# A change to a kernel

A Trainium2 kernel in raw Bass. Each change is traced through the code before it is run; then its result is given, and at the end why.

## The inputs

From the reference program:

~~~python
D_MODEL = 1024
BATCH = 1
SEQ = 512
DEPTH = 2
HEAD_DIM = 64
GROUP_HEADS = 4
GROUP_WIDTH = GROUP_HEADS * HEAD_DIM
N_GROUPS = 4
MIX_WIDTH = N_GROUPS * GROUP_WIDTH
BLOCK = 128
NEG_INF = -1e30
FOX_H = GROUP_HEADS
FOX_BIAS_INIT = 3.0
MLA_H = GROUP_HEADS
MLA_Q_RANK = D_MODEL // 4
MLA_KV_RANK = D_MODEL // 8
MLA_NOPE = HEAD_DIM
MLA_ROPE = HEAD_DIM // 2
MLA_V = HEAD_DIM
ROPE_THETA = 10000.0
SB_H = GROUP_HEADS
SWA_H = GROUP_HEADS
SWA_KV_H = 2
WINDOW = 128
D_FF = ((8 * D_MODEL + 767) // 768) * 256
ALPHA = (2.0 * DEPTH) ** 0.25
BETA = (8.0 * DEPTH) ** -0.25
SPLIT_SIZES = (
    FOX_H * HEAD_DIM, FOX_H * HEAD_DIM, FOX_H * HEAD_DIM, FOX_H,
    MLA_Q_RANK, MLA_KV_RANK, MLA_ROPE,
    SB_H * HEAD_DIM, SB_H * HEAD_DIM, SB_H * HEAD_DIM,
    SWA_H * HEAD_DIM, SWA_KV_H * HEAD_DIM, SWA_KV_H * HEAD_DIM,
)
IN_WIDTH = sum(SPLIT_SIZES)
MIX_WIDTH_2 = D_MODEL
DA_WIDTH = MIX_WIDTH_2 // 2
SC_WIDTH = MIX_WIDTH_2 // 4
DA_HEAD_DIM = 64
Q_BLOCK = 128
def setup_inputs(seed=0):
    out = dict(first_inputs(seed))
    for name, value in second_inputs(seed + 1).items():
        if name != "x":
            out[name + "_2"] = value
    return out
def setup_inputs(seed=0):
    import zlib
    import numpy as np
    out = dict(_drawn_inputs(seed))
    spreads = {}
    factors = {'fox_b_f': 26.392,
     'mla_g_q': 8.0,
     'mla_g_kv': 4.183,
     'swa_sinks': 3.68,
     'mix_g': 2.832,
     'ffn1_norm_2': 4.28,
     'lam_k1_2': 5.857,
     'lam_k2_2': 8.0,
     'subln_gain_2': 20.45,
     'lru_conv_b_2': 13.626,
     'lru_ba_2': 170.939,
     'lru_bx_2': 64.0,
     'ffn2_norm_2': 6.345,
     'final_norm_2': 21.102,
     'mix_norm_2': 3.077,
     'lru_wa_2': 3.109}
    for name, (base, spread) in spreads.items():
        noise = np.random.default_rng([zlib.crc32(name.encode()), seed]).standard_normal(out[name].shape)
        drawn = base * np.exp(spread * noise) if base else spread * noise
        out[name] = __import__('jax').numpy.asarray(drawn.astype(out[name].dtype))
    for name, factor in factors.items():
        out[name] = (out[name] * factor).astype(out[name].dtype)
    return out
~~~

## The kernel

This version passes the check below. Parts that the changes do not touch are left out, as marked.

~~~python
from contextlib import ExitStack, contextmanager
import math
import numpy as np
import concourse.bass as bass
from concourse import mybir
F32 = mybir.dt.float32
F32R = mybir.dt.float32r
ALU = mybir.AluOpType
ACT = mybir.ActivationFunctionType
AX = mybir.AxisListType
P = 128
D = 1024
S = 512
DEPTH = 2
HD = 64
DC = D // P
TT = S // P
# ... lines 18 to 22 left out
BUCKETS = 32
# ... lines 24 to 33 left out
C2 = dict(ffn1=0, mix=8, ffn2=16, sc_w=24, lru_w=30, lru_b=38, ba=40, bx=42, lam=44, subln=46,
          final=47, lq1=55, lk1=56, lq2=57, lk2=58)
# ... lines 36 to 40 left out
HALVES = (slice(0, S // 2), slice(S // 2, S))
# ... lines 42 to 70 left out
    for key, begin, end in DIFF_FILLERS:
# ... lines 72 to 76 left out
    return next((key for key, _, end in DIFF_FILLERS if end == n), None)
# ... lines 78 to 89 left out
    for key, begin, end in FILLERS:
# ... lines 91 to 95 left out
    return next((key for key, _, end in FILLERS if end == n), None)
# ... lines 97 to 106 left out
class Counts:
# ... lines 108 to 118 left out
    def within(self, layer, l):
        kept, self.lap = self.lap, (layer, l)
        yield
        self.lap = kept
# ... lines 123 to 133 left out
    def __init__(self, counts, sem, name, credit=0):
        self.counts, self.sem, self.name, self.credit = counts, sem, name, credit
# ... lines 136 to 143 left out
        for key in mine:
# ... lines 145 to 147 left out
        self.counts.found[self.name] = self.events
# ... lines 149 to 152 left out
        if self.here(key) in known:
            return self.here(key)
        return key if key in known else next(k for k in ((layer, DEPTH - 1, key) for layer in LAYERS) if k in known)
    def done(self, key, n=1):
        key = self.here(key)
        assert key not in self.events, (self.name, key)
        self.total += n
        self.events[key] = [self.total, {}]
        self.open[-1].append(key)
        self.counts.found[self.name] = self.events
        return self.sem, n
    def number(self, key, rounds=None):
# ... lines 165 to 172 left out
    def after(self, key, rounds=None):
        return self.sem, self.number(key, rounds)
# ... lines 175 to 187 left out
def build(nc, t, known):
    counts = Counts(known)
    loop = counts.loop
    with ExitStack() as ctx:
        def sb(name, shape, dt=F32):
            return ctx.enter_context(nc.sbuf_tensor(name, shape, dt))
        def overlay(*entries):
            with ExitStack() as scope:
                return [scope.enter_context(nc.sbuf_tensor(*entry)) for entry in entries]
        counts.signals = []
        def signal(name, credit=0):
            s = Signal(counts, ctx.enter_context(nc.semaphore(name)), name, credit)
            counts.signals.append(s)
            return s
        resid = sb("resid", [P, DC, S])
# ... lines 203 to 205 left out
        ident = sb("ident", [P, P])
# ... lines 207 to 209 left out
        ones = sb("ones", [P, P])
        zero = sb("zero", [P, 2])
        par1 = sb("par1", [P, N1])
        par2 = sb("par2", [P, N2 + 2])
        small = sb("small", [P, 128])
        cum = sb("cum", [4, S])
        sb("to_line", [P, 8])
        scale_by, diag = overlay(("scale_by", [P, S], F32), ("diag", [P, 4 * TT, P], F32))
# ... lines 218 to 224 left out
        work = sb("work", [P, 4, S])
# ... lines 226 to 257 left out
        sb("place_of_h", [P, 2 * FC * S])
        bank_a = [ctx.enter_context(nc.psum_tensor(f"bank_a{i}", [P, S], F32)) for i in range(2)]
        bank_v = [ctx.enter_context(nc.psum_tensor(f"bank_v{i}", [P, S], F32)) for i in range(2)]
        bank_s = [ctx.enter_context(nc.psum_tensor(f"bank_s{i}", [P, S], F32)) for i in range(4)]
        stat_bank = bank_s[3]
        out_in_scores = bank_s[2]
        def factor_banks(s):
            return bank_s[1 + s], bank_s[0 if s else 3]
        def mix_row_bank(g):
            return bank_s[0] if g == 2 else bank_s[3]
        t5_dram = t["t5_rows"]
        def as_r(ap):
            return ap.bitcast(F32R)
        raw_in = [signal(f"raw_in{u}") for u in range(SLOTS)]
        const_in = signal("const_in")
        rel_in = signal("rel_in")
# ... lines 274 to 278 left out
        out_done = signal("out_done")
# ... lines 280 to 283 left out
        sums = signal("sums")
# ... lines 285 to 289 left out
        squared = signal("squared")
        rooted = signal("rooted")
        affine = signal("affine")
        gated = signal("gated")
        act_step = signal("act_step")
        v_read = signal("v_read", 2)
# ... lines 296 to 299 left out
        scaled = signal("scaled")
        diag_ready = signal("diag_ready")
# ... lines 302 to 304 left out
        added = signal("added")
        product = signal("product")
        dve_step = signal("dve_step")
        def row_bank(h):
            return bank_s[s_read.slot(("diff", 3, TT - 1, h % 2), 4)]
        def early_end_bank(c):
            return bank_s[s_read.slot(("diff", 3, TT - 2, c), 4)]
# ... lines 312 to 315 left out
        def _(sp):
            for c in range(0, DC, 2):
                sp.dma_start(resid[:, c, :], t["x"][:, c, :]).then_inc(*x_in[c].done("x", 16))
            with loop(sp, "stream", UNITS // SLOTS) as i:
                for u in range(SLOTS):
# ... lines 321 to 330 stand in the diff
            pool.memset(zero[:, :], 0.0).then_inc(*fills.done("zero"))
            pool.memset(ones[:, :], 1.0).then_inc(*fills.done("ones"))
            pool.wait_ge(*fills.after("ones"))
            with loop(pool, "stream", UNITS // SLOTS):
                for u in range(SLOTS):
                    pool.wait_ge(*raw_in[u].after("unit"))
                    pool.wait_ge(w_used.sem, w_split.before(("unit", u))[1])
                    pool.tensor_tensor(zero[:, 1:2], zero[:, 0:1], zero[:, 0:1], ALU.add)
# ... lines 339 to 343 left out
        def _(pe):
# ... lines 345 to 347 left out
            def v_bank(key):
                pe.wait_ge(*v_read.before(key))
                return bank_v[v_read.slot(key, 2)]
            def s_banks(keys):
                pe.wait_ge(*s_read.before(keys[-1]))
                return [bank_s[s_read.slot(key, 4)] for key in keys]
# ... lines 354 to 372 left out
            def is_split(tag):
                return lambda c: x_lo.after((tag, c))
# ... lines 375 to 393 left out
            def spread(tag, groups=1, diagonal=diag):
                for g in range(groups):
                    pe.wait_ge(*diag_ready.after((tag, g)))
                    pe.matmul(bank_s[g][:, :], ones[:, :], diagonal[:, g * TT:(g + 1) * TT, :], start=True, stop=True
                              ).then_inc(*sums.done((tag, "spread", g)))
            def square_sums(tag, wait=None, source=work[:, 2, :]):
                pe.wait_ge(*(wait or added.after((tag, DC - 1))))
                token_sums((tag, "sum"), source)
# ... lines 402 to 408 left out
            def ln_stats(tag, s):
# ... lines 410 to 416 left out
                for n, sources in enumerate((of_sums, of_squares)):
                    for _, ready in sources:
                        pe.wait_ge(*ready)
                    for t in range(2):
                        column = bank_s[0][:, 4 * s + 2 * n + t:4 * s + 2 * n + t + 1]
                        tile = slice((2 * s + t) * P, (2 * s + t + 1) * P)
                        for k, (source, _) in enumerate(sources):
                            mm = pe.matmul(column, source[:, tile], ones[:, 0:1], start=k == 0, stop=k == len(sources) - 1,
                                           skip_group_check=True)
                mm.then_inc(*sums.done((tag, "stats", s)))
            def ln_spread(tag, s):
                for n, name in enumerate(("rstd", "offset")):
                    pe.wait_ge(*(offset_ready.after((tag, s)) if n else diag_ready.after((tag, name, s))))
                    pe.matmul(factor_banks(s)[n][:, HALVES[1]], ones[:, :], work[:, 2 + s, HALVES[n]], start=True, stop=True,
                              skip_group_check=True).then_inc(*sums.done((tag, name, s)))
# ... lines 432 to 470 left out
            def project_halves(pairs, wait, lag, stats=None, spread_factors=None):
                units, banks = {}, {}
                for s, cut in enumerate(HALVES):
                    for n in range(DC + lag):
                        for p, pair in enumerate(pairs):
# ... lines 476 to 484 left out
                                         c == 0, c == DC - 1)
                                if s == 1 and c == DC - 1:
                                    mm.then_inc(*w_used.done(key))
                        if stats and s == 0 and n == 1:
# ... lines 489 to 494 stand in the diff
                    for s, cut in enumerate(halves):
                        key = (tag, "down", c, s) if len(halves) > 1 else (tag, "down", c)
                        b = v_bank(key)
                        for f in range(FC):
                            i = c * FC + f
                            if i % 8 == 0 and s == 0:
                                unit((tag, "wd", i // 8))
                            u = w_used.slot((tag, "wd", i // 8), SLOTS)
                            if c == 0 and f < 2 * done:
                                pe.wait_ge(*x_lo.after((tag, f"h{f // 2}", f % 2)))
                            elif c == 0:
                                pe.wait_ge(*x_lo.after((tag, "h", f % 2), f // 2 - done))
                            mm = mm3(b[:, cut], *w_tile(u, i % 8), h_hi[:, f, cut], h_lo[:, f, cut], f == 0, f == FC - 1)
                            if i % 8 == 7 and s == len(halves) - 1:
# ... lines 509 to 532 stand in the diff
                project((tag, "gate1", 0), a_bank)
                project((tag, "up1", 0), v_bank,
                        inside={4: lambda: square_sums("rms1", added.after(("first", DC - 1)), ln_sum[:, :])})
                project((tag, "gate1", 1), a_bank, inside={2: lambda: spread("rms1")})
                project((tag, "up1", 1), v_bank)
                ffn_rest(tag, 2)
                down(tag, None, 2)
            def late_half(tag, layer, l):
                def stats():
                    with counts.within(layer, l):
                        ln_stats(tag, 1)
                def spread_factors():
                    with counts.within(layer, l):
                        ln_spread(tag, 1)
                return stats, spread_factors
            def turn(key, source, n):
                pe.wait_ge(*probs_ready.after(key))
                b = a_bank(key)
                for j in range(n):
                    mm = pe.transpose(b[:, j * P:(j + 1) * P], source[:, j * P:(j + 1) * P], ident[:, :])
                mm.then_inc(*turned.done(key))
            heads = DIFF_ITEMS
            def half(n):
                return slice(n * HD, (n + 1) * HD)
# ... lines 557 to 571 left out
            def fox_scores(pair, i):
# ... lines 573 to 576 left out
                for h, b in pair:
                    pe.matmul(b[:, 0:n], aug_q[:, h, cut], aug_k[:, 0:n], start=False, stop=True, skip_group_check=True)
                    pe.matmul(b[:, i * P:n], ident_r[:, :], mask_r[:, :], start=False, stop=True,
                              skip_group_check=True).then_inc(*scores_ready.done(("fox", h, i)))
            def mla_scores(pair, i):
                n, cut = (i + 1) * P, slice(i * P, (i + 1) * P)
                for h, b in pair:
                    pe.matmul(b[:, 0:n], mla_q[0:96, h, cut], mla_k[0:96, h, 0:n], start=True, stop=True)
                    pe.matmul(b[:, i * P:n], ident_r[:, :], mask_r[:, :], start=False, stop=True,
                              skip_group_check=True).then_inc(*scores_ready.done(("mla", h, i)))
            def stick_scores(pair, i):
# ... lines 588 to 591 left out
                for h, b in pair:
                    pe.matmul(b[:, i * P:n], ident_r[:, :], strict_r[:, :], start=False, stop=True,
                              skip_group_check=True).then_inc(*scores_ready.done(("stick", h, i)))
# ... lines 595 to 677 left out
            def diff():
# ... lines 679 to 691 left out
                def head_values(h):
                    pe.wait_ge(*a_read.after(("diff", h, TT - 1)))
                    b = v_bank(("diff", "out", h))
                    for i in range(TT):
                        for j in range(i + 1):
                            mm = pe.matmul(b[:, i * P:(i + 1) * P], da_v[:, j, h * P:(h + 1) * P],
                                           probs2_t[:, h % 2, turned_at(i) + j, :], start=(j == 0), stop=(j == i),
                                           skip_group_check=True)
# ... lines 700 to 732 left out
                ready = {0: a_read.after(("v2", 2)), 1: v_read.after(("k2", 1)), 2: v_read.after(("k2", 2)),
# ... lines 734 to 780 left out
            rows = slice(0, BUCKETS + 1)
# ... lines 782 to 788 left out
            for l in counts.laps("layer1"):
# ... lines 790 to 805 left out
                for n in range(5):
                    b = v_bank(("uq", n))
                    rows = slice(0, 96 if n < 4 else P)
# ... lines 809 to 833 left out
            for l in counts.laps("layer2"):
# ... lines 835 to 840 left out
                square_sums("rms2")
                project(("lg", 1), a_bank)
                spread("rms2")
                pe.wait_ge(*dve_step.after("lam_products"))
                pe.matmul(stat_bank[:, 8:10], ones[0:HD, :], small[0:HD, 64:66], start=True, stop=True,
                          skip_group_check=True).then_inc(*sums.done("lam_sums"))
# ... lines 847 to 849 left out
                for c in range(2):
                    pe.wait_ge(*lru_in.after("lru_w"))
                    pe.wait_ge(*dve_step.after(("xr", c)))
                    for m, name in enumerate("ri"):
# ... lines 854 to 860 left out
                project(("k2", 0), v_bank)
                project_rows("v2", 4, S)
                project(("q2", 1), v_bank)
                pe.wait_ge(*v_read.after(("k2", 0)))
# ... lines 865 to 873 stand in the diff
                return bank_a[a_read.slot(key, 2)]
            def split_hi(tag, c, source, dest=xn_hi):
                act.activation(dest[:, c, :], source, ACT.Copy).then_inc(*x_hi.done((tag, c)))
            def split_hi_half(tag, c, s, source):
                act.activation(xn_hi[:, c, HALVES[s]], source, ACT.Copy).then_inc(*x_hi.done((tag, c, s)))
            def square(key, source, out):
                act.activation(out, source, ACT.Square).then_inc(*squared.done(key))
            def root(tag, groups):
                act.wait_ge(*dve_step.after((tag, "var")))
                act.activation(small[:, 16:16 + groups * TT], small[:, 0:groups * TT], ACT.Sqrt
                               ).then_inc(*rooted.done(tag))
            def copy_bank(key, ready, out, rows=slice(0, P), n=S, func=ACT.Copy, **kw):
                act.wait_ge(*ready.after(key))
                act.activation(out, a_bank(key)[rows, 0:n], func, **kw).then_inc(*a_read.done(key))
            def apply_norm(tag, groups, per, dest):
                for c in range(groups * per):
                    last = c % per == per - 1
                    act.wait_ge(*(scaled if last else value).after((tag, c)))
                    split_hi(tag, c, work[:, c % 4, :], dest)
            def group_square(tag):
                act.wait_ge(*v_read.after((tag, "out", 1)))
                for c in range(2):
                    square((tag, c), qmix[:, OUT_CHUNK[tag] + c, :], group_squares[:, c, :])
            def keep_sums(key, g):
                act.wait_ge(*sums.after((key, "sum")))
                act.activation(small[:, g * TT:(g + 1) * TT], a_bank(key)[:, 0:TT], ACT.Copy).then_inc(*a_read.done(key))
            def gained(tag, column, ready):
                for c in range(DC):
                    ready(c)
                    act.activation(xn_hi[:, c, :], resid[:, c, :], ACT.Copy, scale=par2[:, column + c:column + c + 1]
                                   ).then_inc(*x_hi.done((tag, c)))
# ... lines 905 to 910 stand in the diff
                    act.wait_ge(*(centered.after((tag, c)) if c < 2 else v_read.after(ln_key(tag, c, s))))
                    if c > 1 and (c, s) != (DC - 1, 1):
                        act.wait_ge(*added.after(ln_key(tag, max(c - 2, 1), s, tag, "squares")))
                    if (c, s) == (DC - 1, 1):
                        act.wait_ge(*sums.after((tag, "stats", 0)))
                    square(ln_key(tag, c, s, tag), resid[:, c, ln_cut(s)], ln_square[:, c % 2, ln_cut(s)])
                def factors(s):
                    act.wait_ge(*dve_step.after((tag, "var", s)))
                    act.activation(small[:, 16 * s + 8:16 * s + 10], small[:, 16 * s + 6:16 * s + 8], ACT.Sqrt
                                   ).then_inc(*rooted.done((tag, s)))
                    act.wait_ge(*dve_step.after((tag, "offset", s)))
                    for t in range(2):
                        ins = act.activation(work[:, 2 + s, (2 + t) * P:(3 + t) * P], ident[:, :], ACT.Copy,
                                             scale=small[:, 16 * s + 12 + t:16 * s + 13 + t])
                    ins.then_inc(*offset_ready.done((tag, s)))
                def apply(s, at):
                    cut = HALVES[s]
                    for c in range(DC):
                        gain, bias = par1[:, g + c:g + c + 1], par1[:, b + c:b + c + 1]
                        hi_gain, hi_bias = (small[:, 64 + c:65 + c], small[:, 72 + c:73 + c]) if last else (gain, bias)
                        act.wait_ge(*scaled.after((tag, c, s)))
                        act.activation(xn_hi[:, c, cut], resid[:, c, cut], ACT.Identity, scale=hi_gain, bias=hi_bias
                                       ).then_inc(*x_hi.done((tag, c, s)))
                        act.activation(resid[:, c, cut], resid[:, c, cut], ACT.Identity, scale=gain, bias=bias
# ... lines 935 to 937 left out
                act.activation(small[:, 30:31], ones[:, 0:1], ACT.Sqrt).then_inc(*act_step.done((tag, "root_table")))
# ... lines 939 to 944 left out
                if last:
                    act.wait_ge(*dve_step.after((tag, "gained")))
# ... lines 947 to 949 left out
            def ffn(tag):
                def hidden(k, at, gate, up, h):
                    act.wait_ge(*w_used.after((tag, gate, k)))
                    act.activation(work[:, k, :], a_bank((tag, gate, k))[:, :], ACT.Silu
                                   ).then_inc(*a_read.done((tag, gate, k)))
                    act.wait_ge(*v_read.after((tag, up, k)))
                    act.activation(h_hi[:, at, :], work[:, 2 + k:3 + k, :], ACT.Copy
                                   ).then_inc(*x_hi.done((tag, h, k)))
                for k in range(2):
                    hidden(k, slice(k, k + 1), "gate0", "up0", "h0")
                with loop(act, tag, FC // 2 - 1) as i:
                    for k in range(2):
                        hidden(k, bass.ds(i * 2 + (2 + k), 1), "gate", "up", "h")
# ... lines 963 to 1081 left out
            for l in counts.laps("layer1"):
# ... lines 1083 to 1110 left out
                for h in range(4):
                    for r, part in ((0, 2), (64, 3)):
                        ins = act.activation(aug_q[r:r + 4, h, :], work[0:4, part, :], ACT.Copy, scale=ident[0:4, h:h + 1])
# ... lines 1114 to 1143 left out
            for l in counts.laps("layer2"):
# ... lines 1145 to 1156 left out
                act.activation(t5_hi[:, :, :], t5, ACT.Copy).then_inc(*act_step.done("t5_hi"))
                lam = par2[:, C2["lam"]:C2["lam"] + 2]
                act.activation(small[:, 96:98], lam, ACT.Abs).then_inc(*act_step.done("lam_abs"))
                act.wait_ge(*act_step.after("lam_abs"))
                act.activation(small[:, 98:100], small[:, 96:98], ACT.Exp, scale=-1.0).then_inc(*act_step.done("lam_exp"))
                act.wait_ge(*sums.after("lam_sums"))
                act.activation(small[:, 66:68], stat_bank[:, 8:10], ACT.Exp).then_inc(*act_step.done("lam_sums"))
# ... lines 1164 to 1169 left out
                for c in range(2):
                    act.activation(lru_a[:, c, :], gate_r[:, c, :], ACT.Exp, scale=small[:, 104 + c:105 + c]
                                   ).then_inc(*act_step.done(("lru_a", c)))
                    act.activation(gate_r[:, c, :], gate_r[:, c, :], ACT.Tanh, scale=small[:, 102 + c:103 + c]
                                   ).then_inc(*act_step.done(("tanh", c)))
                for c in range(2):
                    act.wait_ge(*dve_step.after(("mult2", c)))
                    act.activation(gate_r[:, c, :], gate_r[:, c, :], ACT.Sqrt).then_inc(*act_step.done(("mult", c)))
# ... lines 1178 to 1189 left out
                def head_root(first, n):
                    cols = slice(first * TT, (first + n) * TT)
                    act.wait_ge(*dve_step.after(("headvar", first)))
                    act.activation(small[:, 16 + cols.start:16 + cols.stop], small[:, cols], ACT.Sqrt
                                   ).then_inc(*rooted.done(("head", first)))
# ... lines 1195 to 1219 left out
                head_root(3, 1)
                head_hi(3)
                gained("rms3", C2["ffn2"], lambda c: act.wait_ge(*end_kept(c)))
                act.wait_ge(*x_lo.after(("rms3", DC - 1)))
# ... lines 1224 to 1231 stand in the diff
                return bank_v[v_read.slot(key, 2)]
            def step(ins, key):
                ins.then_inc(*dve_step.done(key))
                dve.wait_ge(*dve_step.after(key))
# ... lines 1236 to 1239 left out
            def split_lo_half(tag, c, s):
                dve.wait_ge(*x_hi.after((tag, c, s)))
                dve.tensor_tensor(xn_lo[:, c, HALVES[s]], resid[:, c, HALVES[s]], xn_hi[:, c, HALVES[s]].bitcast(F32),
                                  ALU.subtract).then_inc(*x_lo.done((tag, c, s)))
            def diagonals(tag, groups, column, diagonal=diag):
                for g in range(groups):
                    for tile in range(TT):
                        j = g * TT + tile
                        ins = dve.tensor_scalar(diagonal[:, j, :], ident[:, :], small[:, column + j:column + j + 1],
                                                None, ALU.mult)
                    ins.then_inc(*diag_ready.done((tag, g)))
            def inverse_root(tag, groups, n, eps, source=stat_bank):
                dve.tensor_scalar(small[:, 0:groups * TT], source[:, 0:groups * TT], 1.0 / n, eps,
                                  ALU.mult, ALU.add).then_inc(*dve_step.done((tag, "var")))
                inverse(tag, groups)
            def add_pair(key, a, b):
                dve.tensor_tensor(a, a, b, ALU.add).then_inc(*added.done(key))
            def inverse(tag, groups, diagonal=diag):
                dve.wait_ge(*rooted.after(tag))
                step(dve.reciprocal(small[:, 0:groups * TT], small[:, 16:16 + groups * TT]), (tag, "rstd"))
                diagonals(tag, groups, 0, diagonal)
            def apply_norm(tag, groups, per, source, par, hi, lo):
                total = groups * per
                for c in range(total + 1):
                    if c < total:
                        g, last = c // per, c % per == per - 1
                        if c % per == 0:
                            dve.wait_ge(*sums.after((tag, "spread", g)))
                        if c >= 4:
                            dve.wait_ge(*x_lo.after((tag, c - 4)))
                        dve.scalar_tensor_tensor(out=work[:, c % 4, :], in0=source(c), scalar=par(c), in1=bank_s[g][:, :],
                                                 op0=ALU.mult, op1=ALU.mult
                                                 ).then_inc(*(scaled if last else value).done((tag, c)))
                    if c:
                        split_lo(tag, c - 1, work[:, (c - 1) % 4, :], hi, lo)
            def accumulate(tag, c, out, chunk, ready=None):
                if c:
                    if ready:
                        dve.wait_ge(*ready)
                    if c > 1:
                        dve.wait_ge(*added.after((tag, c - 1)))
                    dve.tensor_tensor(out, chunk(0) if c == 1 else out, chunk(c), ALU.add).then_inc(*added.done((tag, c)))
            def sum_squares(tag, c):
                accumulate(tag, c, work[:, 2, :], lambda c: work[:, c % 2, :], squared.after((tag, c)))
            def factor(tag):
                dve.wait_ge(*sums.after((tag, "sum")))
                inverse_root(tag, 1, D, 1e-6)
                dve.wait_ge(*sums.after((tag, "spread", 0)))
                step(dve.tensor_copy(scale_by[:, :], bank_s[0][:, :]), (tag, "factor"))
            def gained_lo(tag, column, c):
                dve.wait_ge(*x_hi.after((tag, c)))
                dve.scalar_tensor_tensor(out=xn_lo[:, c, :], in0=resid[:, c, :], scalar=par2[:, column + c:column + c + 1],
                                         in1=xn_hi[:, c, :].bitcast(F32), op0=ALU.mult, op1=ALU.subtract
                                         ).then_inc(*x_lo.done((tag, c)))
                sum_squares(tag, c)
            def times_factor(out, signalled, ready, source=None):
                dve.wait_ge(*ready)
                dve.tensor_tensor(out, out if source is None else source, scale_by[:, :], ALU.mult).then_inc(*signalled)
            def col(par, table, name, c=0):
                return par[:, table[name] + c:table[name] + c + 1]
            def norm_ln(tag, ready, last=False):
# ... lines 1301 to 1326 left out
                def factors(s):
                    mean, square, less, var, root, rstd, offset = (small[:, 16 * s + n:16 * s + n + 2]
# ... lines 1329 to 1335 left out
                    dve.tensor_tensor(var, square, less, ALU.add).then_inc(*dve_step.done((tag, "var", s)))
# ... lines 1337 to 1340 left out
                    for t in range(2):
                        ins = dve.tensor_scalar(work[:, 2 + s, t * P:(t + 1) * P], ident[:, :], rstd[:, t:t + 1], None, ALU.mult)
# ... lines 1343 to 1381 left out
                for c in range(2):
                    dve.tensor_tensor(resid[:, c, :], resid[:, c, :], ln_shift[:, :], ALU.add).then_inc(*centered.done((tag, c)))
# ... lines 1384 to 1401 left out
            def ffn(tag):
                def hidden(k, at, gate, up, h):
                    dve.wait_ge(*a_read.after((tag, gate, k)))
                    dve.wait_ge(*w_used.after((tag, up, k)))
                    dve.tensor_tensor(work[:, 2 + k, :], work[:, k, :], v_bank((tag, up, k))[:, :], ALU.mult
                                      ).then_inc(*v_read.done((tag, up, k)))
                    hidden_lo(tag, k, at, h)
                for k in range(2):
                    hidden(k, slice(k, k + 1), "gate0", "up0", "h0")
                with loop(dve, tag, FC // 2 - 1) as i:
                    for k in range(2):
                        hidden(k, bass.ds(i * 2 + (2 + k), 1), "gate", "up", "h")
# ... lines 1414 to 1417 left out
            def ffn_scaled(tag, stats, done=1):
# ... lines 1419 to 1432 left out
                for n in range(done):
                    for k in range(2):
                        hidden(k, slice(2 * n + k, 2 * n + k + 1), f"gate{n}", f"up{n}", f"h{n}")
# ... lines 1436 to 1438 left out
            def down_ready(tag, c):
                end = c * FC + FC - 1
                return w_used.after((tag, "wd", end // 8)) if end % 8 == 7 else sums.after((tag, "down", c))
            def down(tag, after_chunk):
                for c in range(DC):
                    key = (tag, "down", c)
                    dve.wait_ge(*down_ready(tag, c))
# ... lines 1446 to 1451 stand in the diff
            heads = [(h, i) for h in range(4) for i in range(TT)]
            def half(n):
                return slice(n * HD, (n + 1) * HD)
            def largest(n):
                tag, p, i = item_at(n)
                width = min(i + 1, 2) * P + 1 if tag == "swa" else (i + 1) * P
                for k, h in enumerate(PAIRS[tag][p]):
# ... lines 1459 to 1461 left out
                    dve.tensor_reduce(small[:, at:at + 1], bank_s[s_read.slot(key, 4)][:, 0:width], AX.X, ALU.max, negate=True
                                      ).then_inc(*row_max.done(key))
            def normalize(n):
# ... lines 1465 to 1469 left out
                step(dve.reciprocal(small[:, 96 + at:98 + at], small[:, 64 + at:66 + at]), (tag, p, i, "inverse"))
                for k, h in enumerate(heads_of):
# ... lines 1472 to 1534 left out
            def mix_diagonals(g, groups):
# ... lines 1536 to 1538 left out
                for x in range(g, g + groups):
                    for j in range(x * TT, (x + 1) * TT):
                        ins = dve.tensor_scalar(diag[:, j, :], ident[:, :], small[:, j:j + 1], None, ALU.mult)
                    ins.then_inc(*diag_ready.done(("mixrow", x)))
            def mix_apply_chunk(c):
# ... lines 1544 to 1549 left out
                ins = dve.scalar_tensor_tensor(out=work[:, c % 4, :], in0=qmix[:, c, :], scalar=col(par1, C1, "mix_g", c),
# ... lines 1551 to 1573 left out
            rows = slice(0, BUCKETS + 1)
# ... lines 1575 to 1677 left out
            for l in counts.laps("layer2"):
# ... lines 1679 to 1697 left out
                for c in range(2):
# ... lines 1699 to 1703 left out
                    for d in (1, 2, 3):
                        ins = dve.scalar_tensor_tensor(out=xr[:, c, d:S], in0=lru_x[:, c, 0:S - d], scalar=w(3 - d),
# ... lines 1706 to 1716 left out
                    step(dve.scalar_tensor_tensor(out=p, in0=p, scalar=1.0 / k, in1=s2, op0=ALU.add, op1=ALU.mult), ("sp", k))
# ... lines 1718 to 1782 left out
                def head_diagonals(first, n):
# ... lines 1784 to 1786 left out
                    for h in range(first, first + n):
                        for j in range(h * TT, (h + 1) * TT):
                            ins = dve.tensor_scalar(diag[:, j, :], ident[:, :], small[:, j:j + 1], None, ALU.mult)
                        ins.then_inc(*diag_ready.done(("headrow", h)))
# ... lines 1791 to 1798 left out
                dve.wait_ge(*act_step.after("t5_hi"))
# ... lines 1800 to 1809 left out
                for n in range(len(heads) + 1):
# ... lines 1811 to 1819 left out
                    if 1 <= n <= len(heads):
# ... lines 1821 to 1828 left out
                        dve.scalar_tensor_tensor(out=probs2[:, slot, 0:w], in0=probs2[:, slot + 1, 0:w],
                                                 scalar=small[:, 97 + k:98 + k], in1=probs2[:, slot, 0:w],
                                                 op0=ALU.mult, op1=ALU.add).then_inc(*probs_ready.done(("diff", h, i)))
# ... lines 1832 to 1849 left out
                for c in range(DC + 1):
                    if c < DC:
                        dve.wait_ge(*w_used.after(("wout", c)))
                        b = early_end_bank(c) if c < 2 else v_bank(("wout", c))
                        dve.tensor_tensor(resid[:, c, :], resid[:, c, :], b[:, :], ALU.add
                                          ).then_inc(*(end_read if c < 2 else v_read).done(("wout", c)))
                    if c:
# ... lines 1857 to 1867 stand in the diff
def _proj_units(w):
    return [_cols_unit(w[:, c:c + P]) for c in range(0, w.shape[1], P)]
def _row_units(w):
    per = UNIT // w.shape[1]
    return [w[n * per * P:(n + 1) * per * P].reshape(per, P, -1).transpose(1, 0, 2).reshape(P, UNIT)
            for n in range(DC // per)]
def _ffn_units(gate, up, down):
# ... lines 1875 to 1877 left out
    tiles = down.reshape(FC, P, DC, P).transpose(1, 2, 0, 3).reshape(P, FC, UNIT)
# ... lines 1879 to 1881 left out
def _units(a):
# ... lines 1883 to 1885 left out
    for l in range(DEPTH):
        w = a["w_in"][l]
        cut = dict(zip("fq fk fv fg cq ckv kr sq sk sv wq wk wv".split(), np.split(
            w, np.cumsum([256, 256, 256, 4, 256, 128, 32, 256, 256, 256, 256, 128]), axis=1)))
        first = np.zeros((D, P), np.float32)
# ... lines 1891 to 1906 left out
        rows = np.concatenate([cut["sv"], cut["wv"]], 1).reshape(DC, P, 384).transpose(1, 0, 2)
# ... lines 1908 to 1923 left out
def _parameters(a):
    pairs = [0, 2, 1, 3]
    par1 = np.zeros((DEPTH, P, N1), np.float32)
    par2 = np.zeros((DEPTH + 1, P, N2 + 2), np.float32)
# ... lines 1928 to 1958 left out
    par2[DEPTH] = par2[DEPTH - 1]
# ... lines 1960 to 1981 left out
    return dict(ident=np.eye(P, dtype=f32), mask=causal, strict=strict,
                bucket_of=bucket_of, rope=np.ascontiguousarray(rope), alibi=np.ascontiguousarray(alibi))
def arrays(inputs):
    a = {k: np.asarray(v) for k, v in inputs.items()}
    par1, par2, lru_w = _parameters(a)
# ... lines 1987 to 1989 left out
def program(nc, ins):
    t = {name: nc.dram_tensor(f"in_{name}", a.shape, F32, kind="ExternalInput").ap() for name, a in ins.items()}
    t["out"] = nc.dram_tensor("out_0", (P, DC, S), F32, kind="ExternalOutput").ap()
    rows = nc.dram_tensor("t5_rows", (8, P, T5W), F32, kind="Internal")
# ... lines 1994 to 1996 left out
def kernel(**inputs):
    from concourse import bacc
    from concourse.bass_utils import run_bass_kernel_spmd
    ins = arrays(inputs)
# ... lines 2001 to 2009 left out
~~~

## The check

Each version is built for the chip and then run in the instruction-level simulator with its race detector on. The run must end, and the outputs must be finite and agree with the reference within bounds. A version can fail by a data race, a semaphore race, a deadlock, NaN or inf, wrong values, a read of memory that it has not written, or a refusal by the build. The simulator fills memory that was never written with NaN and refuses most reads of bytes that still belong to an earlier tile.

## Change 1, to the kernel above

~~~diff
--- before.py
+++ after.py
@@ -321,10 +321,11 @@
                     sp.wait_ge(*w_split.before(("unit", u)))
                     sp.dma_start(raw[:, u, :], t["w_stream"][i, u]
                                  ).then_inc(*raw_in[u].done("unit", 16))
-            for c in range(0, DC, 2):
-                sp.wait_ge(*scaled.after(("final", c + 1)))
-                sp.dma_start(t["out"][:, c:c + 2, :], resid[:, c:c + 2, :]).then_inc(*out_done.done(("out", c), 16))
-            sp.wait_ge(*out_done.after(("out", DC - 2)))
+            for s, cut in enumerate(HALVES):
+                for c in range(0, DC, 2):
+                    sp.wait_ge(*scaled.after(("final", c + 1, s)))
+                    sp.dma_start(t["out"][:, c:c + 2, cut], resid[:, c:c + 2, cut]).then_inc(*out_done.done(("out", c, s), 16))
+            sp.wait_ge(*out_done.after(("out", DC - 2, 1)))
         @block.gpsimd
         def _(pool):
             pool.sem_inc(w_split.sem, SLOTS)
@@ -489,6 +490,19 @@
                             stats()
                         if spread_factors and s == 0 and n == 6:
                             spread_factors()
+            def final_sums(s, opened, closed):
+                for tile in range(TT):
+                    column, rows = stat_bank[:, tile:tile + 1], slice(tile * P, (tile + 1) * P)
+                    if tile // 2 in opened:
+                        pe.matmul(column, work[:, 2, rows], ones[:, 0:1], start=True, stop=False, skip_group_check=True)
+                    if tile // 2 in closed:
+                        mm = pe.matmul(column, work[:, (DC - 1) % 2, rows], ones[:, 0:1], start=False, stop=True,
+                                       skip_group_check=True)
+                mm.then_inc(*sums.done(("final", "sum", s)))
+            def final_spread(s):
+                pe.wait_ge(*diag_ready.after(("final", s)))
+                pe.matmul(bank_s[s][:, HALVES[0]], ones[:, :], diag[:, 2 * s:2 * s + 2, :], start=True, stop=True
+                          ).then_inc(*sums.done(("final", "spread", s)))
             def down(tag, norm=None, done=1):
                 for c in range(DC):
                     halves = HALVES if norm and c == DC - 1 else (slice(0, S),)
@@ -509,24 +523,30 @@
                                 mm.then_inc(*w_used.done((tag, "wd", i // 8)))
                             elif f == FC - 1:
                                 mm.then_inc(*sums.done(key))
-                            if s == 1 and f == 3:
+                            if s == 1 and f == 3 and norm != "final":
                                 ln_stats(norm, 0)
-                            if s == 1 and f == 14:
+                            if s == 1 and f == 14 and norm != "final":
                                 ln_spread(norm, 0)
-                    if norm and c == 2:
+                            if s == 1 and f == 4 and norm == "final":
+                                pe.wait_ge(*added.after(("final", DC - 2)))
+                                pe.wait_ge(*squared.after(("final", DC - 1, 0)))
+                                final_sums(0, (0, 1), (0,))
+                            if s == 1 and f == 12 and norm == "final":
+                                final_spread(0)
+                    if norm and norm != "final" and c == 2:
                         ln_shift_sum(norm)
             def ffn_rest(tag, done=1):
                 with loop(pe, tag, FC // 2 - done):
                     for k in range(2):
                         project((tag, "gate", k), a_bank)
                         project((tag, "up", k), v_bank)
-            def ffn(tag, split, stats):
+            def ffn(tag, split, stats, norm=None):
                 project((tag, "gate0", 0), a_bank, split)
                 project((tag, "up0", 0), v_bank, inside={3: lambda: square_sums(*stats)})
                 project((tag, "gate0", 1), a_bank, inside={2: lambda: spread(stats[0])})
                 project((tag, "up0", 1), v_bank)
                 ffn_rest(tag)
-                down(tag)
+                down(tag, norm)
             def ffn_halves(tag):
                 project_halves([[((tag, "gate0", k), a_bank), ((tag, "up0", k), v_bank)] for k in range(2)],
                                lambda c, s: x_lo.after(("ln2", c, s)), LN_LAG, *late_half("ln2", "layer1", DEPTH - 1))
@@ -865,9 +885,11 @@
                 pe.wait_ge(*v_read.after(("v2", 3)))
                 pe.wait_ge(*dve_step.after("t5_lo"))
                 diff()
-                ffn("ffn2", is_split("rms3"), ("rms3", None))
-            square_sums("final", added.after(("next", DC - 1)))
-            spread("final")
+                ffn("ffn2", is_split("rms3"), ("rms3", None), "final" if l == DEPTH - 1 else None)
+            with counts.within("layer2", DEPTH - 1):
+                pe.wait_ge(*squared.after(("final", DC - 1, 1)))
+                final_sums(1, (), (1,))
+                final_spread(1)
         @block.scalar
         def _(act):
             def a_bank(key):
@@ -905,6 +927,20 @@
                     if c >= 2:
                         act.wait_ge(*added.after((tag, max(c - 2, 1))))
                     square((tag, c), resid[:, c, :], work[:, c % 2, :])
+            def final_norm():
+                for c in range(DC - 1):
+                    act.wait_ge(*v_read.after(("ffn2", "down", c)))
+                    if c >= 2:
+                        act.wait_ge(*added.after(("final", max(c - 2, 1))))
+                    square(("final", c), resid[:, c, :], work[:, c % 2, :])
+                act.wait_ge(*added.after(("final", DC - 3)))
+                act.activation(small[:, 30:31], ones[:, 0:1], ACT.Sqrt).then_inc(*act_step.done(("final", "root_table")))
+                for s, cut in enumerate(HALVES):
+                    act.wait_ge(*v_read.after(("ffn2", "down", DC - 1, s)))
+                    square(("final", DC - 1, s), resid[:, DC - 1, cut], work[:, (DC - 1) % 2, cut])
+                    act.wait_ge(*dve_step.after(("final", "var", s)))
+                    act.activation(small[:, 16 + 2 * s:18 + 2 * s], small[:, 2 * s:2 * s + 2], ACT.Sqrt
+                                   ).then_inc(*rooted.done(("final", s)))
             def norm_ln(tag, columns, last=False):
                 g, b = (C1[x] for x in columns)
                 def square_of(c, s):
@@ -1224,8 +1260,10 @@
                 act.dma_start(par2[:, :], t["par2"][l + 1]).then_inc(*par2_in.done("next", 16))
                 ffn_scaled("ffn2", "rms3")
                 act.wait_ge(*par2_in.after("next"))
-                gained("next", C2["ffn1"], lambda c: act.wait_ge(*v_read.after(("ffn2", "down", c))))
-            root("final", 1)
+                if l < DEPTH - 1:
+                    gained("next", C2["ffn1"], lambda c: act.wait_ge(*v_read.after(("ffn2", "down", c))))
+                else:
+                    final_norm()
         @block.vector
         def _(dve):
             def v_bank(key):
@@ -1446,6 +1484,30 @@
                     dve.scalar_tensor_tensor(out=resid[:, c, :], in0=v_bank(key)[:, :], scalar=0.5,
                                              in1=resid[:, c, :], op0=ALU.mult, op1=ALU.add).then_inc(*v_read.done(key))
                     after_chunk(c)
+            def final_norm():
+                def add_half(key, cut, ready):
+                    dve.wait_ge(*ready)
+                    dve.scalar_tensor_tensor(out=resid[:, key[2], cut], in0=v_bank(key)[:, cut], scalar=0.5,
+                                             in1=resid[:, key[2], cut], op0=ALU.mult, op1=ALU.add).then_inc(*v_read.done(key))
+                for c in range(DC - 1):
+                    add_half(("ffn2", "down", c), slice(0, S), down_ready("ffn2", c))
+                    accumulate("final", c, work[:, 2, :], lambda c: work[:, c % 2, :], squared.after(("final", c)))
+                for s, cut in enumerate(HALVES):
+                    key = ("ffn2", "down", DC - 1, s)
+                    add_half(key, cut, down_ready("ffn2", DC - 1) if s else sums.after(key))
+                    dve.wait_ge(*sums.after(("final", "sum", s)))
+                    dve.tensor_scalar(small[:, 2 * s:2 * s + 2], stat_bank[:, 2 * s:2 * s + 2], 1.0 / D, 1e-6,
+                                      ALU.mult, ALU.add).then_inc(*dve_step.done(("final", "var", s)))
+                    dve.wait_ge(*rooted.after(("final", s)))
+                    step(dve.reciprocal(small[:, 32 + 2 * s:34 + 2 * s], small[:, 16 + 2 * s:18 + 2 * s]), ("final", "rstd", s))
+                    for tile in (2 * s, 2 * s + 1):
+                        ins = dve.tensor_scalar(diag[:, tile, :], ident[:, :], small[:, 32 + tile:33 + tile], None, ALU.mult)
+                    ins.then_inc(*diag_ready.done(("final", s)))
+                    dve.wait_ge(*sums.after(("final", "spread", s)))
+                    for c in range(DC):
+                        dve.scalar_tensor_tensor(out=resid[:, c, cut], in0=resid[:, c, cut], scalar=col(par2, C2, "final", c),
+                                                 in1=bank_s[s][:, HALVES[0]], op0=ALU.mult, op1=ALU.mult
+                                                 ).then_inc(*scaled.done(("final", c, s)))
             def keep(key, ready, out, rows=slice(0, P), n=S):
                 dve.wait_ge(*ready.after(key))
                 dve.tensor_copy(out, v_bank(key)[rows, 0:n]).then_inc(*v_read.done(key))
@@ -1857,11 +1919,10 @@
                         gained_lo("rms3", C2["ffn2"], c - 1)
                 ffn_scaled("ffn2", "rms3")
                 dve.wait_ge(*par2_in.after("next"))
-                down("ffn2", lambda c: gained_lo("next", C2["ffn1"], c))
-            factor("final")
-            for c in range(DC):
-                dve.scalar_tensor_tensor(out=resid[:, c, :], in0=resid[:, c, :], scalar=col(par2, C2, "final", c),
-                                         in1=scale_by[:, :], op0=ALU.mult, op1=ALU.mult).then_inc(*scaled.done(("final", c)))
+                if l < DEPTH - 1:
+                    down("ffn2", lambda c: gained_lo("next", C2["ffn1"], c))
+                else:
+                    final_norm()
     return counts.found
 def _cols_unit(w):
     return w.reshape(DC, P, P).transpose(1, 0, 2).reshape(P, UNIT)
~~~

### Trace

1. Hunks in order.
   - SP: output stores are split into halves, waiting on `scaled ("final", c+1, s)`, with keys `("out", c, s)`.
   - PE: new `final_sums` (`stat_bank` = `bank_s[3]`, columns 0..3, `work[:, 2]`, `work[:, 1]`) and `final_spread` (`bank_s[0]`, `bank_s[1]`).
   - PE `down`: splits chunk 7 for norm "final", with new calls at f == 4 and f == 12. `ffn` gets a `norm`. The end of layer2 is replaced by `final_sums(1, (), (1,))` and `final_spread(1)`.
   - ACT: new `final_norm` with squares, a table-warming Sqrt into `small[:, 30:31]`, and half roots. It replaces `gained("next")` in the last lap and the old `root`.
   - DVE: new `final_norm` with `add_half`, accumulate, half factors, diagonals and scaling. It replaces `factor("final")` and the full scaling.

2. Stores. SP waits for `("final", 1, 0)`, then 3, 5, 7, then the same for s = 1. DVE increments `scaled` for s = 0, c = 0..7, then s = 1, in that same order. Bytes `resid[:, c:c+2, cut]` are written last by those two `scaled` instructions, and later DVE writes to these two chunks touch the other half only. This closes.

3. The split of chunk 7. FC = 2816/128 = 22, so c = 7 covers i = 154..175. Half 0 has i = 175 at f = 21 with s = 0, so the `elif` gives `sums ("ffn2","down",7,0)`, which DVE waits on through `sums.after(key)`. Half 1 at i = 175 increments `w_used (…,"wd",21)`, and `down_ready("ffn2", 7)` computes end = 175, 175 % 8 = 7, hence that same event. `v_bank` is called once per half on both sides with the same key. This agrees.

4. Square buffers. ACT writes chunk c into `work[:, c % 2]`. For c = 2 and 3 it waits `added` 1, which has read both slots. For c = 4 it waits `added` 2, and for c = 6 `added` 4. Chunk 7 goes to slot 1, last read by `added` 5, and `act.wait_ge(*added.after(("final", DC - 3)))` is exactly `added` 5. The accumulator `work[:, 2]` is written by DVE for c = 1..6, from c = 2 on with a wait on the previous `added` each time. The buffers hold.

5. Could the waits inside PE's second half deadlock? At s = 1, f = 4 PE waits `added ("final", 6)` and `squared ("final", 7, 0)`. The square needs `v_read ("ffn2","down",7,0)`, which needs half 0's sums event, already issued by PE. At f = 12 PE waits `diag_ready ("final", 0)`, which needs `final_sums(0)` issued at f = 4, then var, root and reciprocal. DVE then waits for the spread of f = 12, and afterwards for wd 21 at f = 21. There is no cycle.

6. `final_sums(0, (0, 1), (0,))` by hand:
   - tile 0: start on column 0, then the closing matmul on column 0; `mm` = that closing one.
   - tile 1: start on column 1, then closing; `mm` = tile 1's closing matmul.
   - tile 2: tile // 2 = 1 is in `opened`, not in `closed`; a matmul with start=True is issued to column 2, and `mm` is unchanged.
   - tile 3: the same on column 3, `mm` unchanged.

   Then `mm.then_inc(*sums.done(("final", "sum", s)))` attaches to tile 1's closing matmul, with two more PE writes into `bank_s[3]` behind it.

7. What waits on that increment? DVE has done `add_half(("ffn2","down",7,0))`, which ACT needed before PE could pass f = 4, so DVE is normally parked at `dve.wait_ge(*sums.after(("final", "sum", s)))`. When tile 1's closer completes, DVE reads `stat_bank[:, 0:2]`. PE has the matmuls for columns 2 and 3 still to run. All are 128 partitions of bank_s[3]. No semaphore orders those two PE writes with the DVE read: the next PE wait on DVE work is `diag_ready` at f = 12, later in the PE stream. The Trainium skill's PSUM page states that a TensorE write and a VectorE read of one bank and quadrant collide even at disjoint columns, so different columns do not help.

8. Is this conflict met on the ordinary schedule? The two remaining writes follow directly after the incrementing matmul, while DVE is already waiting. Nothing makes DVE later than them. The older `ln_stats` attaches its increment to the final matmul of the loop, so it does not have this gap.

9. Accumulation bits of the same bank. Tile 2's start sets column 2's bit, then tile 3's start=True clears the bits of the whole 2 KiB bank in the written quadrants (PSUM page of the Trainium skill) and sets only column 3. Later `final_sums(1, (), (1,))` issues start=False on column 2: bit clear, so it overwrites. Column 2 then holds only chunk 7's squares, without chunks 0..6. Tokens 256..383 would be scaled by far too large a factor. Column 3 keeps its bit and adds properly. This is a second, value fault, visible only in the final comparison.

10. Second half sums. In `final_sums(1, …)` tiles 2 and 3 are closed and `mm` is tile 3's closer, the last instruction, so that increment covers its bank. `final_spread(0)` writes `bank_s[0]` and `final_spread(1)` `bank_s[1]`; DVE's reads of bank 0 for scaling do not meet PE's bank 1 or bank 3 writes. This is clean.

11. Remaining DVE and ACT operands. `small[:, 0:2]` to `small[:, 16:18]` is guarded by `dve_step` "var" and `rooted`; the reciprocal is stepped before the diagonals read `small[:, 32 + tile]`. `work[:, 2]` has no later writer after the opened matmuls. `resid[:, 7, cut0]` is read by ACT's square before `scaled`, ordered through squared, PE and sums. Each DVE instruction has one PSUM tensor input at most. Nothing further is found.

12. Weighing: the unordered PE writes of columns 2 and 3 against DVE's read of columns 0..1 in `bank_s[3]` occur during the run, before any output is compared. The lost partial sum of column 2 is certain too but would show only at the end. The forecast is a PSUM bank conflict reported first, with wrong values as the alternative if disjoint columns escape the detector.

Verdict before the run: it fails with a data race (chance of passing: 3 in 100).

### Result

The version failed with a data race.

~~~text
PsumBankConflict: PSUM bank conflict (core 0): DVE READ(bank_s3) and the earlier PE WRITE(bank_s3) both use PSUM bank 7, partitions 0-31, and nothing orders them: the earlier instruction is PE instruction #14789 and engine DVE is only synchronized with PE instructions through #14787.
Prior Instruction I-11554 :  PE Matmult out=[dt.float32@bank_s3_set+3:[[512, 128], [1, 1]]] in=[dt.float32@ones_set:[[128, 128], [1, 1]], dt.float32@work_set+1408:[[2048, 128], [1, 128]]] start_tensor_calc=True stop_tensor_calc=False tile_size=(128, 128) tile_position=(0, 0) 
Current Instruction I-17236 : DVE TensorScalarPtr wait:S[sums]>=202 out=[dt.float32@small_set:[[128, 128], [1, 2]]] in=[dt.float32@bank_s3_set:[[512, 128], [1, 2]], 0.0009765625, 0.000001] op0=AluOpType.mult reverse0=False op1=AluOpType.add reverse1=False apply_transpose=False is_tensor_scalar_addr=False is_scalar_tensor_tensor=False is_tensor_tensor_scan=False negate_second_output=False  update:S[dve_step]++1
~~~

## Trying a fix

Step 7 found this fault. DVE's `wait:S[sums]>=202` covers PE only through #14787, tile 1's closer, while the conflicting #14789, at `bank_s3_set+3`, is tile 3's opening. The increment belongs on the last matmul. The patch also mends step 9's lost column 2.

~~~diff
--- before.py
+++ after.py
@@ -495,5 +495,6 @@
                     column, rows = stat_bank[:, tile:tile + 1], slice(tile * P, (tile + 1) * P)
                     if tile // 2 in opened:
-                        pe.matmul(column, work[:, 2, rows], ones[:, 0:1], start=True, stop=False, skip_group_check=True)
+                        mm = pe.matmul(column, work[:, 2, rows], ones[:, 0:1], start=tile == 0, stop=False,
+                                       skip_group_check=True)
                     if tile // 2 in closed:
                         mm = pe.matmul(column, work[:, (DC - 1) % 2, rows], ones[:, 0:1], start=False, stop=True,
~~~

For s = 0 the increment now sits on tile 3's opening, so DVE's read follows every write to the bank; for s = 1 it stays on tile 3's closer. Only tile 0 clears the written-bits, so columns 1 to 3 first overwrite and then accumulate, and column 2 keeps chunks 0 to 6. The increment count is unchanged. The remaining risk is a check on reading columns 0 and 1 while columns 2 and 3 are unfinished, or a fault in left-out lines. Chance of passing: 88 in 100.

The patched version passed the check.

The run confirms that moving the increment to the last matmul, with `start=tile == 0`, satisfies the check; the patched version was not run on a chip, and neither of the two edits was tested alone. The patch cures the fault and keeps the early opening, but DVE's first half now waits for tiles 2 and 3 to open. Another mend, which was not run, is to open them in `final_sums(1, ...)`. The forecast's "every write to the bank" is too wide: `final_sums(1, ...)` writes later, after `diag_ready`.

## Why change 1 failed

The rule comes from the message and the Trainium skill's PSUM page: accesses of two engines have to be kept apart by bank and quadrant, not by column. The increment that the reader waits for therefore has to cover every write there that is not ordered after the read. The printed `ln_stats` does this, with its `mm.then_inc` after the loops. The old final sums went through `token_sums`, whose lines are left out.

The fault can also occur on a chip. The PSUM page gives a collision error and wrong read data when the accesses overlap. Whether they overlap on a given run is timing, and was not tried on a chip.

The trace in hindsight. The forecast was right. Step 6, which found the increment with two writes behind it, decided the case together with step 7's bank rule.

Step 9's second fault was not run alone; it follows from the PSUM page. The patched version lacks it, because `start=tile == 0` clears the bits once, before any other column is opened. Step 8's placing of DVE as already waiting is a timing estimate, which the conflict does not need.

To carry over. When one loop opens some PSUM accumulation groups and closes others, check that the increment covers every matmul into the bank and quadrant that the waiter reads, except those ordered after that read. The last closing matmul need not be the last of them. Check too that no group left open shares a bank and quadrant with a later `start=True`.
